# A change to a kernel

A Trainium2 kernel in raw Bass. Each change is traced through the code before it is run; then its result is given, and at the end why.

## The inputs

From the reference program:

~~~python
D_MODEL = 2048
BATCH = 1
SEQ = 256
DEPTH = 1
N_META = 16
BLOCK_Q = 128
D_MIX = D_MODEL
D_ATTN = D_MIX // 2
D_CONV = D_MIX - D_ATTN
ATTN_HEAD_DIM = 128
N_ATTN_HEADS = D_ATTN // ATTN_HEAD_DIM
CONV_GROUP_DIM = 128
N_CONV_GROUPS = D_CONV // CONV_GROUP_DIM
GROUP_DIM = 128
N_GROUPS = D_MIX // GROUP_DIM
CONV_WIDTH = 3
D_FF = -(-8 * D_MODEL // (3 * 256)) * 256
D_IN = 3 * D_ATTN + 3 * D_CONV + N_ATTN_HEADS
EPS = 1e-6
NEG = -1e30
GRID_W = 64
CTX_LEN = 256
MLA_HEADS = 8
MLA_NOPE = 128
MLA_ROPE = 64
MLA_V = 128
MLA_Q_RANK = 512
MLA_KV_RANK = 512
MLA_SCALE = (MLA_NOPE + MLA_ROPE) ** -0.5
ROPE_BASE = 10000.0
NA_HEADS = 4
NA_HEAD_DIM = 128
NA_KH = 8
NA_KW = 16
NA_SCALE = NA_HEAD_DIM ** -0.5
FN_GROUPS = 4
FN_CH = 128
MLA_WIDTH = MLA_HEADS * MLA_V
NA_WIDTH = NA_HEADS * NA_HEAD_DIM
FN_WIDTH = FN_GROUPS * FN_CH
MIX_WIDTH = MLA_WIDTH + NA_WIDTH + FN_WIDTH
IN_SPLITS = (MLA_Q_RANK, MLA_KV_RANK, MLA_ROPE, NA_WIDTH, NA_WIDTH, NA_WIDTH, FN_WIDTH)
def setup_inputs(seed=0):
    out = dict(first_inputs(seed))
    for name, value in second_inputs(seed + 1).items():
        if name != "x":
            out[name + "_2"] = value
    return out
def setup_inputs(seed=0):
    import zlib
    import numpy as np
    out = dict(_drawn_inputs(seed))
    spreads = {}
    factors = {'out_gain': 3.505,
     'norm_ffn': 4.808,
     'final_norm': 2.731,
     'g_attn_2': 8.0,
     'g_ffn_2': 4.315,
     'g_q_2': 8.0,
     'g_kv_2': 8.0,
     'na_rpb_2': 8.0,
     'conv_b_2': 4.97,
     'g_final_2': 2.781}
    for name, (base, spread) in spreads.items():
        noise = np.random.default_rng([zlib.crc32(name.encode()), seed]).standard_normal(out[name].shape)
        drawn = base * np.exp(spread * noise) if base else spread * noise
        out[name] = __import__('jax').numpy.asarray(drawn.astype(out[name].dtype))
    for name, factor in factors.items():
        out[name] = (out[name] * factor).astype(out[name].dtype)
    return out
~~~

## The kernel

This version passes the check below. Parts that the changes do not touch are left out, as marked.

~~~python
from contextlib import ExitStack
import numpy as np
import concourse.bass as bass
from concourse import mybir
F32 = mybir.dt.float32
F32R = mybir.dt.float32r
ALU = mybir.AluOpType
ACT = mybir.ActivationFunctionType
AX_X = mybir.AxisListType.X
P = 128
D = 2048
KT = D // P
NX = 256
NM = 16
N1 = NM + NX
HEADS = 8
# ... lines 17 to 93 left out
for _n, _w in (("norm_mix", 16), ("out_gain", 16), ("norm_ffn", 16), ("final_norm", 16), ("g_attn", 16),
               ("g_ffn", 16), ("g_final", 16), ("g_q", 4), ("g_kv", 4),
               ("b_mod", MOD_TILES), ("conv1", 24), ("conv2_w0", 88), ("conv2_w1", 88), ("conv2_w2", 88),
               ("conv2_b", 88), ("b_f", 1), ("eps", 1), ("one", 1), ("scratch", 1)):
# ... lines 98 to 101 left out
for _n, _w in (("ident", P), ("mean", P), ("causal", 2 * N1)):
# ... lines 103 to 114 left out
def build(nc, tokens, ctx_tokens, cols_d, tables1_d, tables2_d, stream, mod_stream, c_rows, na_bias_d, w_fnet_d, out):
    stack = ExitStack()
    with stack:
        def sem(name):
            return stack.enter_context(nc.semaphore(name))
# ... lines 120 to 224 left out
        ps = stack.enter_context(nc.psum_tensor("ps", [P, 8, 512], F32))
# ... lines 226 to 229 left out
        def col(name, i=0, n=1):
            return cols[:, COLS[name][0] + i:COLS[name][0] + i + n]
# ... lines 232 to 235 left out
        ident, mean = tab("ident"), tab("mean")
# ... lines 237 to 253 left out
        mod_done = sem("mod_done")
        gm_done = sem("gm_done")
        sq_ready, sq_added = sem("sq_ready"), sem("sq_added")
        mix_hi, mix_lo, mix_row, k_scaled = sem("mix_hi"), sem("mix_lo"), sem("mix_row"), sem("k_scaled")
        stat_ready, std_ready, inv_ready, rstd_ready = sem("stat_ready"), sem("std_ready"), sem("inv_ready"), sem("rstd_ready")
        sum_sq, sum_added, tile0_done = sem("sum_sq"), sem("sum_added"), sem("tile0_done")
        gsum_step, rstd_copied, qsq_ready, kvsq_ready = sem("gsum_step"), sem("rstd_copied"), sem("qsq_ready"), sem("kvsq_ready")
        csq_ready, csq_added = sem("csq_ready"), sem("csq_added")
        kvsq_added, qsq_added = sem("kvsq_added"), sem("qsq_added")
        cxn_ready, cx_hi, cx_done = sem("cxn_ready"), sem("cx_hi"), sem("cx_done")
        xn_ready, xs_hi, xs_ready = sem("xn_ready"), sem("xs_hi"), sem("xs_ready")
        x_final = sem("x_final")
        hg_ready = sem("hg_ready")
        hu_hi, hu_ready = sem("hu_hi"), sem("hu_ready")
        meta_zero = sem("meta_zero")
        f_act, f_dve, cq_psum, cq_ready = sem("f_act"), sem("f_dve"), sem("cq_psum"), sem("cq_ready")
        vt_ready, vtok_ready = sem("vt_ready"), sem("vtok_ready")
        s_ready, s_taken, max_ready, exp_ready = sem("s_ready"), sem("s_taken"), sem("max_ready"), sem("exp_ready")
# ... lines 272 to 278 stand in the diff
        na_bias_ready = sem("na_bias_ready")
        fn_a, fn_ab, fn_b, fn_sp, fn_c = sem("fn_a"), sem("fn_ab"), sem("fn_b"), sem("fn_sp"), sem("fn_c")
        y2_hi, y2_ready = sem("y2_hi"), sem("y2_ready")
        s2_ready, s2_half, max2_ready, nmax2_ready = sem("s2_ready"), sem("s2_half"), sem("max2_ready"), sem("nmax2_ready")
        s2_bias = sem("s2_bias")
        exp2_ready, rsum2_ready, p2_ready = sem("exp2_ready"), sem("rsum2_ready"), sem("p2_ready")
        pt2_psum, pt2_ready, o2_ready = sem("pt2_psum"), sem("pt2_ready"), sem("o2_ready")
        kr_step = sem("kr_step")
        rot_psum, rot_step, rope_ready = sem("rot_psum"), sem("rot_step"), sem("rope_ready")
        fin_gained, fin_psum = sem("fin_gained"), sem("fin_psum")
        fin_half = [sem("fin_half0"), sem("fin_half1")]
        out_done = sem("out_done")
        NORMS = {"mix": (N1, KT), "ffn1": (NX, KT), "ctx": (NX, KT), "final1": (NX, KT), "attn2": (NX, KT),
                 "kv": (2 * NX, 4), "q": (NX, 4), "ffn2": (NX, KT), "final2": (NX, KT)}
        NTH = {name: i for i, name in enumerate(NORMS)}
        STAT = {name: NTH[name] - (NTH[name] > NTH["final1"]) for name in NORMS}
        def token_tiles(name):
            n = NORMS[name][0]
            return [(th, min(P, n - th * P)) for th in range(-(-n // P))]
# ... lines 298 to 332 left out
            HID[ly.name], HV[ly.name] = n_hid, n_hv
            if ly.name[:2] == "up":
                n_hid += ly.its * 2
                if ly.name in ("up1s", "up2s") or ly.name[:3] == "up2":
                    n_hv += ly.its * 2
        def run(eng, ly, body):
            if ly.loop:
                with eng.Fori(0, ly.its) as it:
                    body(it)
            else:
                for it in range(ly.its):
                    body(it)
        def ahead(ly, it, hf, j):
            k = ly.base + RING + hf * ly.c + j
            if not ly.loop and k + it * ly.cpi >= N_CHUNKS:
                return None
            if ly.loop:
                return k + it * ly.cpi, k % RING, k // RING + it * (ly.cpi // RING)
# ... lines 351 to 358 stand in the diff
            return tok[:, 190 + 2 * g:190 + 2 * g + 2 * n]
        def ginv(g, n=1):
# ... lines 361 to 372 stand in the diff
            return LY["conv1"].tbase + 4 + n
        def value_bank(g, t):
            return t // 2 if g == 3 else t
        def value_half(g, t):
            return t % 2 * HW if g == 3 else 0
        def score_bank2(hd, qt, local):
            return (4 if hd % 2 == 0 or local else 2) + qt
        def mix_bank2(hd, local):
            if local:
                return 4 if hd == NA_HEADS - 1 else hd % 2
            return hd % 2 if hd < HEADS - 2 else 4 + hd % 2
        def pt_buffer(n):
            return pt2[(n - NA_HEADS) % 2 if n >= NA_HEADS else 0]
        def tiles_done(ly):
            return 1 + (ly.mbase + ly.its * len(ly.dots)) // 2
        block = stack.enter_context(nc.Block())
        @block.sync
        def _(sp_):
# ... lines 391 to 414 left out
            for ly in LAYERS:
                def body(it, ly=ly):
                    for hf in range(ly.halves):
                        for j in range(ly.c):
# ... lines 419 to 427 left out
                            if ly.name == "kv1" and (hf, j) == (1, 2):
                                sp_.dma_start(cbx[:, :, :].rearrange("p a n -> p (a n)"), c_rows[0].partition_broadcast(P))\
# ... lines 430 to 437 left out
                            if ly.name == "conv1" and (hf, j) == (9, 0):
                                sp_.wait_ge(y_ready, HEADS)
                                sp_.dma_start(cbc[:, :, :].rearrange("p a n -> p (a n)"), c_rows[1].partition_broadcast(P))\
# ... lines 441 to 446 left out
            for q in range(4):
                for th in range(2):
                    sp_.wait_ge(fin_half[th], q + 1)
# ... lines 450 to 453 left out
        def _(act):
# ... lines 455 to 463 left out
            def first_taps(ly, it, hf, chunk=None):
                tile0 = HID[ly.name] - HID["up2s"]
                act.wait_ge(chunk_used, (last_chunk(ly, it, hf) if chunk is None else chunk) + 5)
                for t in range(2):
                    c = tile0 + hf * FT + t
                    act.activation(cv[:, t, hf, :], ps[:, 2 * hf + t, 0:NX], ACT.Identity, bias=dcol("conv2_b", it * 2 + c),
                                   scale=dcol("conv2_w1", it * 2 + c)).then_inc(cv_first, 1)
            def load_sqrt():
                act.activation(col("scratch"), col("one"), ACT.Sqrt)
            def token_std(name, bank=4):
                act.wait_ge(stat_ready, STAT[name] + 1)
                for rows, c0, c1 in token_columns(name):
                    src = ps[0:rows, 4:6, 0] if name in ("ffn1", "final1", "ffn2", "final2") else ps[0:rows, bank, c0:c1]
                    ins = act.activation(tok_std(name)[0:rows, c0:c1], src, ACT.Sqrt,
                                         bias=cols[0:rows, COLS["eps"][0]:COLS["eps"][0] + 1])
                ins.then_inc(std_ready, 1)
            def norm_hi(name, dst, shift=None, after=None):
                for k in range(NORMS[name][1]):
# ... lines 482 to 484 left out
                    else:
                        act.activation(dst(k), xn_tile(name, k), ACT.Identity, bias=shift(k)).then_inc(xs_hi, 1)
                    if after is not None:
                        after(k)
            def first_tile(k):
                act.activation(x1(k, 0), h[:, k, :], ACT.Copy, scale=col("norm_mix", k)).then_inc(mix_hi, 1)
# ... lines 491 to 494 left out
            def first_squares(b):
                act.activation(z[:, 32 + 4 * b:36 + 4 * b, :], h[:, 4 * b:4 * b + 4, :], ACT.Square,
# ... lines 497 to 501 left out
            act.activation(gm[:, 0, 0:1], att[:, 0, 0:1], ACT.Square)
# ... lines 503 to 561 left out
            act.activation(fl[0:GR, 1, :], fl[0:GR, 2, :], ACT.Ln, bias=1.0).then_inc(f_act, 1)
# ... lines 563 to 577 left out
                    act.activation(vtok[0:rows, i % 3, 512 * (i // 3):512 * (i // 3) + 512], ps[0:rows, 4 + i % 2, :],
                                   ACT.Copy, scale=tok_inv("mix")[0:rows, i % 3:i % 3 + 1]).then_inc(vtok_ready, 1)
            def exps(hd):
                for qt in range(2):
                    u = 2 * hd + qt
                    act.wait_ge(max_ready, u + 1)
                    act.activation(p1[:, hd % 2, qt, :], p1[:, hd % 2, qt, :], ACT.Exp, bias=att[:, 0, u:u + 1],
                                   accum_out=att[:, 1, u:u + 1]).then_inc(exp_ready, 1)
            def normalised(hd):
                for qt in range(2):
                    u = 2 * hd + qt
                    act.wait_ge(rsum_ready, u + 1)
                    act.activation(p1[:, hd % 2, qt, :], p1[:, hd % 2, qt, :], ACT.Copy, scale=att[:, 2, u:u + 1])\
                       .then_inc(p_ready, 1)
            def take_pt(hd):
                act.wait_ge(pt_psum, hd + 1)
                act.activation(pt1[:, 0:2, :], ps[:, 6, :].rearrange("p (k n) -> p k n", k=2), ACT.Copy)
                act.activation(pt1[0:NM, 2, :], ps[0:NM, 7, 0:NX], ACT.Copy).then_inc(pt_ready, 1)
# ... lines 596 to 604 stand in the diff
                    act.wait_ge(conv_u, g + 1)
                    act.activation(z[:, 40 + g, 0:NX], z[:, 32 + g, NM - 2:N1 - 2], ACT.Copy, scale=col("conv1", g)).then_inc(conv_w0, 1)
            def conv_squares(hf):
                kind, g = conv_half(hf)
                if kind == "b":
# ... lines 610 to 618 stand in the diff
                act.activation(out_, gx[:, b % 2 * 4:b % 2 * 4 + 4, :], ACT.Copy).then_inc(gn_hi, 1)
            conv = LY["conv1"]
# ... lines 621 to 626 stand in the diff
                    conv_first(hf - 1)
                if hf < HEADS:
                    normalised(hf)
# ... lines 630 to 647 stand in the diff
            conv_squares(11)
            def plain_hi(n):
                act.activation(unscaled(n)[:, 0, :], hx[:, n, :], ACT.Copy, scale=col("norm_ffn", n)).then_inc(hu_hi, 1)
            def gained(n):
                act.activation(hg[:, n, :], hx[:, n, :], ACT.Copy, scale=gm[:, 2, n:n + 1]).then_inc(hg_ready, 1)
            def final_gained(n):
                act.activation(hg_final[:, n, :], hx[:, n, :], ACT.Copy, scale=col("g_final", n)).then_inc(fin_gained, 1)
            def residual(ly, sums=False, gain=None, after_first=None):
                def squares(it, hf):
                    n0 = it * ly.tpi + 2 * hf
                    if final_half(ly, it, hf):
                        for t in range(2):
                            act.wait_ge(*tiles_added(ly, n0 + t + 1))
                            if ly.name == "out1":
                                plain_hi(n0 + t)
                            if gain is not None:
                                act.activation(gsqb[:, hf % 2, t, :], hx[:, n0 + t, :], ACT.Square, scale=dcol(gain, n0 + t))
                            act.activation(sqb[:, hf % 2, t, :], hx[:, n0 + t, :], ACT.Square,
# ... lines 666 to 673 left out
                    if gain is not None:
                        for t in range(2):
                            act.activation(gsqb[:, hf % 2, t, :],
                                           hx[:, bass.ds(n0 + t, 1), :].rearrange("p a n -> p (a n)"),
                                           ACT.Square, scale=dcol(gain, n0 + t))
                    act.activation(sqb[:, hf % 2, :, :], hx[:, bass.ds(n0, 2), :], ACT.Square,
# ... lines 680 to 689 left out
                def body(it):
                    for hf in range(ly.halves):
# ... lines 692 to 696 left out
                        if ly.name == "out1" and hf == 2:
                            squares(it, 0)
                        if sums and hf >= 1:
                            squares(it, hf - 1)
# ... lines 701 to 703 left out
                    if sums:
                        squares(it, ly.halves - 1)
# ... lines 706 to 755 left out
                ly = LY["up2" + part]
                def body(it):
                    prepare(ly, it, 0, 0, 3)
                    first_taps(ly, it, 0)
                    prepare(ly, it, 0, 3)
                    prepare(ly, it, 1, 0, 1)
                    for t in range(2):
                        act.wait_ge(bank_free, emptied(ly, it, 0, t))
                        act.activation(sg[:, t, :], cv[:, t, 0, :], ACT.Silu).then_inc(sg_ready, 1)
                    prepare(ly, it, 1, 1, 3)
                    first_taps(ly, it, 1)
                    prepare(ly, it, 1, 3)
                    hidden_hi(ly, it, lambda t: (hv_ready, HV[ly.name] + it * 2 + t + 1))
                run(act, ly, body)
            def ctx_silu(it, hf):
                if hf == 2:
                    silu_rows(cbc, 1)
                if hf == 5:
# ... lines 774 to 780 stand in the diff
            residual(LY["out1"], sums=True, after_first=ctx_silu)
            def ctx_squares(it):
                act.wait_ge(ctx_in, 16 * (it + 1))
                act.wait_ge(csq_added, it + 1)
                act.activation(csq[:, :, :], cx[:, bass.ds(it * 2, 2), :], ACT.Square, scale=KT ** -0.5).then_inc(csq_ready, 1)
            def ctx_square(it, hf):
                if hf == 1:
                    act.wait_ge(ctx_in, 16 * (it + 7))
                    act.wait_ge(csq_added, it + 8)
                    act.activation(csq[:, 0, :], cx[:, bass.ds(it + 12, 1), :].rearrange("p a n -> p (a n)"), ACT.Square,
                                   scale=KT ** -0.5).then_inc(csq_ready, 1)
            plain_part()
            gated1("a", ctx_squares)
            load_sqrt()
            residual(LY["dn1a"], after_first=ctx_square)
            token_std("ctx")
            gated1("b")
            residual(LY["dn1b"])
            gated1("c")
            def ctx_hi(it, hf):
# ... lines 801 to 804 left out
                for t in range(2):
                    ins = act.activation(hs2[:, 1, bass.ds(n0 + t, 1), 0, :].rearrange("p a n -> p (a n)"),
                                         cx[:, bass.ds(n0 + t, 1), :].rearrange("p a n -> p (a n)"), ACT.Identity,
                                         bias=modx[:, bass.ds(n0 + t + M_SHIFT1, 1)])
# ... lines 809 to 814 left out
            act.activation(tok_std("attn2")[:, 0:2], tok[:, 74:76], ACT.Sqrt, bias=col("eps")).then_inc(std_ready, 1)
# ... lines 816 to 823 left out
            act.activation(kvsq[:, :, :], zj[:, 0:4, :], ACT.Square, scale=0.5).then_inc(kvsq_ready, 1)
            plain(LY["kr"])
            def latents(it, hf):
                if (it, hf) == (0, 1):
                    token_std("kv")
                if (it, hf) == (1, 0):
# ... lines 830 to 832 left out
                    act.activation(sq[:, 1, 0:4 * NX].rearrange("p (k n) -> p k n", k=4), zx[:, 0:4, :], ACT.Square, scale=0.5)\
# ... lines 834 to 840 left out
            def exps2(first, hd, scale, local):
# ... lines 842 to 847 left out
                for qt in range(2):
# ... lines 849 to 851 left out
                    act.activation(p2[:, hd % 2, qt, :], src, ACT.Exp, bias=att[:, 0, u % 16:u % 16 + 1],
# ... lines 853 to 921 left out
            def ffn2_hi(first, tiles):
                for k in range(first, first + tiles):
                    act.wait_ge(xn_ready, SPLIT["ffn2"] + k + 1)
                    act.activation(hs[:, k, 0, :], hg[:, k, :], ACT.Identity, bias=mod[:, M_SHIFT2 + k:M_SHIFT2 + k + 1]).then_inc(xs_hi, 1)
# ... lines 926 to 953 left out
        def _(pe):
# ... lines 955 to 1010 left out
            def token_stats(name, sums, bank=4, last=True):
                if NTH[name] >= 1:
                    pe.wait_ge(std_ready, NTH[name])
                for th, rows in token_tiles(name):
                    for i, x in enumerate(sums):
                        ins = pe.matmul(ps[0:rows, bank, th:th + 1], x[:, th * P:th * P + rows], mean[:, 0:1],
# ... lines 1017 to 1019 left out
            def spread(name, bank, values=None):
                pe.wait_ge(inv_ready, NTH[name] + 1)
                for th, rows in token_tiles(name):
                    ins = pe.matmul(ps[:, bank, th * P:th * P + rows], (tok_inv(name) if values is None else values)[0:rows, th:th + 1].to_broadcast([rows, P]),
                                    ident[0:rows, 0:rows], start=True, stop=True)
                ins.then_inc(rstd_ready, 1)
            def residual_stats(name, norm, gain=False, before_last=None):
# ... lines 1027 to 1032 left out
                for i in range(last + 1):
# ... lines 1034 to 1037 left out
                    for total, part, c0 in kinds:
                        x = total[:, i, :] if i < tiles else part[:, 1, i - tiles, :]
                        for th in range(2):
                            ins = pe.matmul(ps[:, 4 + c0 + th, 0:1], x[:, th * P:th * P + P], mean[:, 0:1],
# ... lines 1042 to 1113 left out
                    if n == 12:
                        gates_by_token()
            def scores(hd):
                row = pick[:, hd:hd + 1].to_broadcast([P, P])
                if hd == 0:
                    pe.wait_ge(f_dve, 9)
                pe.wait_ge(bank_free, LY["q1"].tbase + 4 + hd + 1)
                pe.wait_ge(k_scaled, 2)
                for qt in range(2):
                    q0 = NM + qt * P
                    if hd == 0:
                        pe.wait_ge(cq_ready, 1)
                    else:
                        pe.wait_ge(s_taken, 2 * (hd - 1) + qt + 1)
                    s = ps[:, 4 + qt, 0:N1]
                    pe.matmul(s, z[:, 16 + hd, q0:q0 + P], z[:, hd, :], start=True, stop=False)
                    pe.matmul(s, row, flr[:, 0, :], start=False, stop=True).then_inc(s_ready, 1)
            def transposed(hd):
# ... lines 1132 to 1137 stand in the diff
                                     p1[:, hd % 2, qt, kt * P:kt * P + P], ident)
                    ins = pe.transpose(ps[0:NM, 7, qt * P:qt * P + P], p1[:, hd % 2, qt, 2 * P:N1], ident)
                ins.then_inc(pt_psum, 1)
            def mix(hd):
                pe.wait_ge(pt_ready, hd + 1)
                for kt in range(3):
# ... lines 1144 to 1191 stand in the diff
                conv_piece(hf, 3)
            def project(ly, xs, x_ready=None):
                def body(it):
                    for hf in range(ly.halves):
                        triple(ly, it, hf, NX, xs, x_ready if hf == 0 else None)
                run(pe, ly, body)
            def pair_of(x):
                return lambda kt: (x[:, kt, 0, :], x[:, kt, 1, :])
            def opener(bank, x):
                pe.matmul(ps[:, bank, :].rearrange("p (a n) -> p a n", a=2), x[:, 0, 0:P], x, start=True, stop=True)
            def out_piece(hf, j, turn):
                piece(LY["out1"], 0, hf, j, NX, lambda kt: (ys(kt)[:, 0, :], ys(kt)[:, 1, :]),
                      (lambda kt: (gn_ready, kt // 4 + 1)) if hf < 2 else None, turn=turn)
# ... lines 1205 to 1214 stand in the diff
                        opener(7, ysh[:, 0])
                    out_piece(hf, j, 4 * hf + j)
            def first_norm(j):
                if j == 1:
                    residual_stats("out1", "ffn1")
                if j == 2:
                    spread("ffn1", 5)
                    opener(7, unscaled(0))
            ly = LY["up1s"]
            for it in range(ly.its):
                for hf in range(ly.halves):
                    triple(ly, it, hf, NX, lambda kt: (unscaled(kt)[:, 0, :], unscaled(kt)[:, 1, :]),
                           (lambda kt: (hu_ready, kt + 1)) if it == 0 and hf == 0 else None,
                           after_chunk=first_norm if it == 0 and hf == 0 else None)
            def gated_part(tag, part, first_tile):
                project(LY["up" + tag + part], pair_of(hs), lambda kt: (xs_ready, first_tile + kt + 1))
            def down_part(tag, part):
                up = LY["up" + tag + ("s" if part == "a" else part)]
# ... lines 1233 to 1457 left out
            def by_token_final(first, tiles):
                for k in range(first, first + tiles):
                    pe.wait_ge(fin_gained, k + 1)
                    for th in range(2):
                        ins = pe.transpose(ps[:, OUT_BANKS[k // 4][th], k % 4 * P:k % 4 * P + P],
                                           hg_final[:, k, th * P:th * P + P], ident)
# ... lines 1464 to 1475 left out
        def _(dve):
# ... lines 1477 to 1484 left out
            def mod_dot(ly, it, m):
# ... lines 1486 to 1510 left out
                bias = cols[:, bass.ds(tile + COLS["b_mod"][0], 1)]
                dve.wait_ge(wm_used, n + 3)
                if not x_only:
                    dve.wait_ge(ctx_dot, nc_ + 1)
                    dve.scalar_tensor_tensor(modx[:, bass.ds(tile, 1)], mp[:, 1, 0:1], mp[:, 1, 1:2], bias, ALU.add, ALU.add)
                dve.scalar_tensor_tensor(mod[:, bass.ds(tile, 1)], mine[:, 0:1], mine[:, 1:2], bias, ALU.add, ALU.add)\
# ... lines 1517 to 1534 left out
            def token_inv(name):
                dve.wait_ge(std_ready, NTH[name] + 1)
                for rows, c0, c1 in token_columns(name):
                    ins = dve.reciprocal(tok_inv(name)[0:rows, c0:c1], tok_std(name)[0:rows, c0:c1])
# ... lines 1539 to 1570 left out
            def first_lo_tile(k):
                dve.wait_ge(mix_hi, k + 1)
                dve.scalar_tensor_tensor(x1(k, 1), h[:, k, :], col("norm_mix", k), x1(k, 0).bitcast(F32),
# ... lines 1574 to 1594 left out
            split_lo(1, 1)
            first_rest(1)
            split_lo(2, 2)
            split_lo(3, 3)
            first_rest(2)
            prepare(kv, 0, 0, 0, 1)
            first_rest(3)
            prepare(kv, 0, 0, 1)
            prepare(kv, 0, 1)
            prepare(kv, 0, 2, 0, 1)
            dve.wait_ge(sq_ready, 2)
            add_squares(32, 36, 4)
            prepare(kv, 0, 2, 1, 2)
            dve.wait_ge(sq_ready, 4)
            add_squares(40, 44, 4)
            prepare(kv, 0, 2, 2, 3)
            dve.wait_ge(sq_added, 2)
            add_squares(32, 40, 4)
            dve.wait_ge(sq_added, 3)
# ... lines 1614 to 1619 stand in the diff
            prepare(kv, 0, 3, 0, 3)
            token_inv("mix")
            prepare(kv, 0, 3, 3)
            for hf in range(4, kv.halves):
                prepare(kv, 0, hf)
                if hf == 4:
                    dve.wait_ge(mix_row, 1)
                    dve.wait_ge(bank_free, 4 + 2 * 4)
                    scale_k(0)
                if hf == 5:
                    scale_k(4)
            prepare(LY["f1"], 0, 0)
            dve.wait_ge(chunk_used, last_chunk(LY["f1"], 0, 0) + 5)
            dve.tensor_copy(fl[0:32, 0, :], ps[32:GR, 6, 0:N1]).then_inc(f_dve, 1)
            dve.tensor_copy(fl[32:GR, 0, :], ps[0:32, 6, 0:N1]).then_inc(f_dve, 1)
            dve.wait_ge(f_dve, 2)
            dve.tensor_tensor(fl[0:GR, 0, :], ps[0:GR, 6, 0:N1], fl[0:GR, 0, :], ALU.add).then_inc(f_dve, 1)
            dve.wait_ge(f_dve, 3)
            dve.tensor_tensor(fl[0:GR, 0, :], fl[0:GR, 0, :], mix_r[0:GR, :], ALU.mult).then_inc(f_dve, 1)
# ... lines 1639 to 1681 left out
            def conv_taps(hf):
# ... lines 1683 to 1685 left out
                dve.scalar_tensor_tensor(dst, z[:, 32 + g, NM - 1:N1 - 1], col("conv1", 8 + g), dst, ALU.mult, ALU.add)\
                   .then_inc(conv_step, 1)
                dve.wait_ge(conv_step, 3 * g + 1)
                dve.scalar_tensor_tensor(dst, z[:, 32 + g, NM:N1], col("conv1", 16 + g), dst, ALU.mult, ALU.add)\
# ... lines 1690 to 1694 left out
                dve.wait_ge(chunk_used, last_chunk(LY["conv1"], 0, hf) + 5)
                for t in range(2):
                    dve.wait_ge(conv_step, 3 * (g + t) + 3)
                    dve.tensor_tensor(z[:, 24 + g + t, NM:N1], ps[:, (2 * hf + t) % 4, 2:NX + 2], z[:, 40 + g + t, 0:NX],
                                      ALU.mult).then_inc(bank_free, 1)
            def masked(hd):
                for qt in range(2):
                    u = 2 * hd + qt
                    dve.wait_ge(s_ready, u + 1)
                    dve.scalar_tensor_tensor(p1[:, hd % 2, qt, :], ps[:, 4 + qt, 0:N1],
                                             cq[:, qt, hd:hd + 1], causal[:, qt, :], ALU.add, ALU.add).then_inc(s_taken, 1)
                for qt in range(2):
                    u = 2 * hd + qt
                    dve.wait_ge(s_taken, u + 1)
                    dve.tensor_reduce(att[:, 0, u:u + 1], p1[:, hd % 2, qt, :], AX_X, ALU.max, negate=True)\
                       .then_inc(max_ready, 1)
            def inverse_sums(hd):
                for qt in range(2):
# ... lines 1713 to 1726 stand in the diff
                part = ysh[:, 4 * b:4 * b + 4] if b < 2 else ysc[:, 4 * b - 8:4 * b - 4]
                dve.wait_ge(gn_hi, b + 1)
                dve.tensor_tensor(part[:, :, 1, :], gx[:, b % 2 * 4:b % 2 * 4 + 4, :], part[:, :, 0, :].bitcast(F32),
                                  ALU.subtract).then_inc(gn_ready, 1)
            conv = LY["conv1"]
            for hf in range(conv.halves):
                if hf >= 1:
                    if conv_half(hf - 1)[0] == "u":
                        conv_input(hf - 1)
                    else:
                        conv_output(hf - 1)
                if hf < HEADS:
# ... lines 1739 to 1744 stand in the diff
                if hf >= 1 and conv_half(hf - 1)[0] == "u":
                    conv_taps(hf - 1)
# ... lines 1747 to 1762 stand in the diff
            prepare(conv, 0, 11, 3)
            def plain_lo(n):
                dve.wait_ge(hu_hi, n + 1)
                dve.scalar_tensor_tensor(unscaled(n)[:, 1, :], hx[:, n, :], col("norm_ffn", n), unscaled(n)[:, 0, :].bitcast(F32),
                                         ALU.mult, ALU.subtract).then_inc(hu_ready, 1)
            def residual(ly, gate=None, sums=False, gsums=False, before=None, after=None, free=None):
                halves = ly.its * ly.halves
                def add_tiles(it, hf, last):
                    if final_half(ly, it, hf):
                        dve.wait_ge(tile0_done, list(SUMS).index(ly.name) + 1)
                    else:
                        dve.wait_ge(chunk_used, last + 5)
                    for t in range(2):
                        if t == 1:
                            dve.wait_ge(chunk_used, last + 5)
                        n = it * ly.tpi + 2 * hf + t
                        hk = h[:, bass.ds(n, 1), NM:N1].rearrange("p a n -> p (a n)")
                        made = ps[:, (2 * hf + t) % 4, 0:NX]
                        if gate is None:
                            dve.tensor_tensor(hk, made, hk, ALU.add).then_inc(bank_free, 1)
                        else:
                            dve.scalar_tensor_tensor(hk, made, mod[:, bass.ds(gate + n, 1)], hk, ALU.mult, ALU.add)\
                               .then_inc(bank_free, 1)
                def first_two(it):
                    gn_apply(8, 4)
# ... lines 1788 to 1794 stand in the diff
                    gn_rest(3)
                    clear_sums()
                    add_last(0, 1)
                    prepare(ly, it, 0, 3)
                    prepare(ly, it, 1, 0, 2)
                    add_tiles(it, 0, ly.base + 6)
                    prepare(ly, it, 1, 2, 3)
                    add_tiles(it, 1, ly.base + 7)
                    prepare(ly, it, 1, 3)
                def body(it):
                    for hf in range(ly.halves):
                        if ly.name == "out1" and hf < 2:
                            if hf == 1:
                                first_two(it)
                            continue
                        if before is not None:
                            before(it, hf)
                        prepare(ly, it, hf, 0, 1)
# ... lines 1813 to 1875 left out
            def ffn1_scaled(b):
                if b >= 1:
                    dve.wait_ge(xs_ready, 4 * b)
                for k in range(4 * b, 4 * b + 4):
                    dve.scalar_tensor_tensor(ffn1_rows(k), hx[:, k, :], col("norm_ffn", k), ps[:, 5, 0:NX], ALU.mult, ALU.mult)\
# ... lines 1881 to 1952 left out
            dve.scalar_tensor_tensor(gm[:, 1, :], modx[:, M_SCALE1:M_SCALE1 + KT], 1.0, col("g_attn", 0, KT), ALU.add, ALU.mult)\
               .then_inc(gm_done, 1)
            dve.scalar_tensor_tensor(gm[:, 0, :], mod[:, M_SCALE1:M_SCALE1 + KT], 1.0, col("g_attn", 0, KT), ALU.add, ALU.mult)\
               .then_inc(gm_done, 1)
            dve.wait_ge(gm_done, 2)
            dve.tensor_tensor(gm[:, 0, :], gm[:, 0, :], col("final_norm", 0, KT), ALU.mult).then_inc(gm_done, 1)
            dve.wait_ge(rstd_ready, NTH["ctx"] + 1)
            def one(x, n):
                return x[:, bass.ds(n, 1), :].rearrange("p a n -> p (a n)")
            def ctx_scale(it, hf):
                for t in range(2):
                    n = it * LY["dn1b"].tpi + 2 * hf + t
                    ins = dve.scalar_tensor_tensor(one(cx, n), one(cx, n), gm[:, 1, bass.ds(n, 1)], ps[:, 6, 0:NX],
# ... lines 1966 to 1970 left out
            def ctx_lo(it, hf):
# ... lines 1972 to 1974 left out
                for t in range(2):
                    n = it * LY["dn1c"].tpi + 2 * hf + t
                    part = hs2[:, 1, bass.ds(n, 1), :, :].rearrange("p a b n -> p (a b) n")
                    ins = dve.scalar_tensor_tensor(part[:, 1, :], one(cx, n), modx[:, bass.ds(n + M_SHIFT1, 1)], part[:, 0, :].bitcast(F32),
# ... lines 1979 to 1994 left out
            def scale_x(first, tiles):
                dve.wait_ge(rstd_ready, NTH["attn2"] + 1)
                for k in range(first, first + tiles):
                    dve.scalar_tensor_tensor(hx[:, k, :], hx[:, k, :], col("final_norm", k), ps[:, 5, 0:NX], ALU.mult, ALU.mult)\
# ... lines 1999 to 2024 left out
            def latent_scaled(name, src, rs):
                for k in range(4):
                    dve.scalar_tensor_tensor(src[:, k, :], src[:, k, :], col("g_" + name, k), rs, ALU.mult, ALU.mult)\
# ... lines 2028 to 2055 left out
            dve.scalar_tensor_tensor(gm[:, 2, :], mod[:, M_SCALE2:M_SCALE2 + KT], 1.0, col("g_ffn", 0, KT), ALU.add, ALU.mult)\
# ... lines 2057 to 2078 left out
            def normalised2(first, hd):
                for qt in range(2):
                    u = 2 * (first + hd) + qt
                    dve.wait_ge(exp2_ready, u + 1)
                    dve.reciprocal(att[:, 2, u % 16:u % 16 + 1], att[:, 1, u % 16:u % 16 + 1]).then_inc(rsum2_ready, 1)
# ... lines 2084 to 2263 left out
def tables():
    t = {"ident": np.eye(P), "mean": np.full((P, P), 1 / P)}
# ... lines 2266 to 2286 left out
    first = np.clip(w - 8, 0, 48)
# ... lines 2288 to 2291 left out
def kernel(**inputs):
# ... lines 2293 to 2354 left out
    packed = [columns(vectors[n]) if n in vectors else b_f if n == "b_f" else np.full((P, 1), {"eps": EPS, "one": 1.0, "scratch": 0.0}[n], np.float32)
# ... lines 2356 to 2360 left out
    bias = np.stack([toeplitz[:, 7 - r:11 - r] for r in range(4)], 1)
    na_bias = bias.reshape(NA_HEADS, 2, 2, 4, 64, 64).transpose(2, 4, 0, 1, 3, 5).reshape(P, NA_HEADS, 2, NX)
# ... lines 2363 to 2376 left out
    for name in arrays:
        arrays[name] = np.ascontiguousarray(arrays[name])
        args.append(nc.dram_tensor("in_" + name, arrays[name].shape, F32, kind="ExternalInput").ap())
    args.append(nc.dram_tensor("out_tokens", (2, P, D), F32, kind="ExternalOutput").ap())
# ... lines 2381 to 2383 left out
~~~

## The check

Each version is built for the chip and then run in the instruction-level simulator with its race detector on. The run must end, and the outputs must be finite and agree with the reference within bounds. A version can fail by a data race, a semaphore race, a deadlock, NaN or inf, wrong values, a read of memory that it has not written, or a refusal by the build. The simulator fills memory that was never written with NaN and refuses most reads of bytes that still belong to an earlier tile. The race detector takes semaphore waits and drains, with what follows from them, as order. Queue order serves between TensorE's matmuls and transposes, except in the row-tile case below; on another engine it does not order a compute instruction's write after an earlier compute instruction's read, whatever the distance. It also counts as data races, when nothing orders them, two engines on one PSUM bank and 32-partition quadrant, reads included; two matmuls from different row tiles of one tiling mode into one bank and quadrant; and two Pool instructions in which different Q7 cores both read or both write the same 16 partitions, the cores being counted from each operand's start partition. A wait on an engine's compute instruction covers its earlier compute instructions. Most reads of SBUF or PSUM bytes last written under another tensor's name are refused, padding included.

## Change 1, to the kernel above

~~~diff
--- before.py
+++ after.py
@@ -272,7 +272,9 @@
         rsum_ready, p_ready = sem("rsum_ready"), sem("p_ready")
         pt_psum, pt_ready, o_ready, y_ready = sem("pt_psum"), sem("pt_ready"), sem("o_ready"), sem("y_ready")
         conv_u, conv_w0, conv_step, conv_sq = sem("conv_u"), sem("conv_w0"), sem("conv_step"), sem("conv_sq")
-        gn_stat, conv_stat, gn_std, gn_r, gn_bc = sem("gn_stat"), sem("conv_stat"), sem("gn_std"), sem("gn_r"), sem("gn_bc")
+        gn_stat, conv_stat, gn_std, gn_r, gn_last = sem("gn_stat"), sem("conv_stat"), sem("gn_std"), sem("gn_r"), sem("gn_last")
+        gn_one = sem("gn_one")
+        gn_out, gn_bc = [sem("gn_out0"), sem("gn_out1")], [sem("gn_bc0"), sem("gn_bc1"), sem("gn_bc2")]
         gn_y, gn_hi, gn_ready = sem("gn_y"), sem("gn_hi"), sem("gn_ready")
         sg_ready, hv_ready, hid_hi, hid_ready = sem("sg_ready"), sem("hv_ready"), sem("hid_hi"), sem("hid_ready")
         cv_first, cv_step, rstd_kept = sem("cv_first"), sem("cv_step"), sem("rstd_kept")
@@ -351,8 +353,15 @@
             return k + it * ly.cpi, (k + it * ly.cpi) % RING, (k + it * ly.cpi) // RING
         def last_chunk(ly, it, hf):
             return ly.base + (hf + 1) * ly.c - 1 + it * ly.cpi
-        def head_sq(hd):
-            return z[:, 46 + hd % 2, 0:NX]
+        GN_GROUPS = (6, 8)
+        GN_READS = ((0, 6), (6, 2), (8, 6))
+        gn_lines = [nc.dram_tensor(f"gn_lines{b}", (GN_GROUPS[b], NX), F32, kind="Internal").ap() for b in range(2)]
+        def gn_tiles(g, n=1):
+            return z[:, (8 if g < 8 else 32) + g:(8 if g < 8 else 32) + g + n, 0:NX]
+        def gn_means(b):
+            return ps[:, 6 - b, 0:NX]
+        def gn_line(b):
+            return z[0:GN_GROUPS[b], 32 + b, 0:NX]
         def gstat(g, n=1):
             return ps[:, 4, 480 + 2 * g:480 + 2 * g + 2 * n]
         def gstd(g, n=1):
@@ -361,12 +370,10 @@
             return tok[:, 222 + 2 * g:222 + 2 * g + 2 * n]
         def conv_half(hf):
             return ("b", 2 * (hf // 3)) if hf % 3 == 2 else ("u", 2 * (hf // 3) + hf % 3)
-        def gn_bank(g):
-            if g < 8:
-                return 5 + g // 2 if g < 6 else 5
-            return {8: 6, 10: 7, 12: 5, 14: 4}[g - g % 2]
         def gn_row(g):
-            return ps[:, gn_bank(g), g % 2 * NX:g % 2 * NX + NX]
+            if g >= 14:
+                return ps[:, 4, g % 2 * NX:g % 2 * NX + NX]
+            return gn_tiles(g)[:, 0, :]
         def ys(g):
             return ysh[:, g] if g < 8 else ysc[:, g - 8]
         def conv_freed(n):
@@ -596,9 +603,7 @@
             def take_y(hd):
                 act.wait_ge(o_ready, hd + 1)
                 act.activation(z[:, 16 + hd, NM:N1], ps[:, 7, NX:2 * NX], ACT.Copy)
-                if hd >= 2:
-                    act.wait_ge(gn_stat, hd - 1)
-                act.activation(head_sq(hd), ps[:, 7, NX:2 * NX], ACT.Square).then_inc(y_ready, 1)
+                act.activation(z[:, 8 + hd, 0:NX], ps[:, 7, NX:2 * NX], ACT.Square).then_inc(y_ready, 1)
             def conv_first(hf):
                 kind, g = conv_half(hf)
                 if kind == "u":
@@ -610,9 +615,21 @@
                     for t in range(2):
                         act.wait_ge(bank_free, conv_freed(2 * hf + t + 1))
                         act.activation(z[:, 40 + g + t, 0:NX], z[:, 24 + g + t, NM:N1], ACT.Square).then_inc(conv_sq, 1)
-            def gn_root(first, groups, stat):
-                act.wait_ge(*stat)
-                act.activation(gstd(first, groups), gstat(first, groups), ACT.Sqrt, bias=col("eps")).then_inc(gn_std, 1)
+            def gn_root(b):
+                n = GN_GROUPS[b]
+                act.wait_ge(gn_stat, b + 1)
+                act.activation(gn_line(b), gn_means(b)[0:n], ACT.Sqrt, bias=col("eps")[0:n]).then_inc(gn_std, 1)
+            def gn_write(b):
+                act.wait_ge(gn_r, b + 1)
+                act.dma_start(gn_lines[b], gn_line(b)).then_inc(gn_out[b], 16)
+            def gn_read(k):
+                first, n = GN_READS[k]
+                b = min(k, 1)
+                act.wait_ge(gn_out[b], 16)
+                act.dma_start(gn_tiles(first, n), gn_lines[b][first - 6 * b:first - 6 * b + n].partition_broadcast(P)).then_inc(gn_bc[k], 16)
+            def gn_root_last():
+                act.wait_ge(conv_stat, 2)
+                act.activation(gstd(14, 2), gstat(14, 2), ACT.Sqrt, bias=col("eps")).then_inc(gn_std, 1)
             def gn_high(b):
                 act.wait_ge(gn_y, 4 * b + 4)
                 out_ = ysh[:, 4 * b:4 * b + 4, 0, :] if b < 2 else ysc[:, 4 * b - 8:4 * b - 4, 0, :]
@@ -621,6 +638,8 @@
             for hf in range(conv.halves):
                 if hf >= 1:
                     prepare(conv, 0, hf - 1, 3)
+                if hf == 10:
+                    gn_write(1)
                 if hf < HEADS:
                     exps(hf)
                 if hf >= 1:
@@ -630,18 +649,25 @@
                 prepare(conv, 0, hf, 0, 1)
                 if hf >= 1:
                     conv_squares(hf - 1)
+                if hf == HEADS:
+                    gn_write(0)
                 if hf == 10:
                     gn_high(0)
+                if hf == 7:
+                    gn_root(0)
                 prepare(conv, 0, hf, 1, 2)
                 if hf < HEADS:
                     take_pt(hf)
                 if hf == HEADS:
-                    gn_root(0, HEADS, (gn_stat, HEADS))
+                    gn_read(0)
                 if hf == 10:
-                    gn_root(HEADS, 6, (conv_stat, 6))
+                    gn_read(1)
+                    gn_read(2)
                 prepare(conv, 0, hf, 2, 3)
                 if hf < HEADS:
                     take_y(hf)
+                if hf == 9:
+                    gn_root(1)
                 if hf == 11:
                     gn_high(1)
             prepare(conv, 0, 11, 3)
@@ -774,7 +800,7 @@
                     load_sqrt()
             gn_high(2)
             prepare(LY["out1"], 0, 0, 0, 2)
-            gn_root(14, 2, (conv_stat, 8))
+            gn_root_last()
             prepare(LY["out1"], 0, 0, 2)
             gn_high(3)
             prepare(LY["out1"], 0, 1)
@@ -1132,6 +1158,8 @@
                 pe.wait_ge(p_ready, 2 * hd + 2)
                 if hd >= 1:
                     pe.wait_ge(y_ready, hd)
+                if hd == 7:
+                    pe.wait_ge(gn_std, 1)
                 for qt in range(2):
                     for kt in range(2):
                         pe.transpose(ps[:, 6, kt * NX + qt * P:kt * NX + qt * P + P],
@@ -1144,48 +1172,45 @@
                     ins = pe.matmul(ps[:, 7, NX:2 * NX], vtok[:, kt, hd * P:hd * P + P], pt1[:, kt, :],
                                     start=kt == 0, stop=kt == 2)
                 ins.then_inc(o_ready, 1)
-            def group_stats(g, squares):
-                for th in range(2):
-                    ins = pe.matmul(gstat(g)[:, th:th + 1], squares[:, th * P:th * P + P], mean[:, 0:1], start=True, stop=True)
-                return ins
-            def head_stats(hd):
-                pe.wait_ge(y_ready, hd + 1)
-                pe.wait_ge(s_taken, min(2 * hd + 3, 2 * HEADS))
-                group_stats(hd, head_sq(hd)).then_inc(gn_stat, 1)
-            def conv_stats(g):
-                for t in range(2):
-                    pe.wait_ge(conv_sq, g + t + 1)
-                    group_stats(HEADS + g + t, z[:, 40 + g + t, 0:NX]).then_inc(conv_stat, 1)
-            def gn_spread(first, groups):
-                for g in range(first, first + groups):
+            def group_stats(b):
+                if b == 0:
+                    pe.wait_ge(gn_one, 3)
+                    pe.wait_ge(y_ready, 6)
+                else:
+                    pe.wait_ge(y_ready, HEADS)
+                    pe.wait_ge(conv_sq, 6)
+                    pe.wait_ge(s_taken, 2 * HEADS)
+                n = GN_GROUPS[b]
+                for r in range(n):
+                    one = z[:, 30, 7 - r:7 + P - r]
+                    ins = pe.matmul(gn_means(b), one, gn_tiles(6 * b + r)[:, 0, :], start=r == 0, stop=r == n - 1)
+                ins.then_inc(gn_stat, 1)
+            def last_stats():
+                for g in (14, 15):
+                    pe.wait_ge(conv_sq, g - 7)
+                    for th in range(2):
+                        ins = pe.matmul(gstat(g)[:, th:th + 1], z[:, 32 + g, th * P:th * P + P], mean[:, 0:1], start=True, stop=True)
+                    ins.then_inc(conv_stat, 1)
+            def last_spread():
+                pe.wait_ge(gn_r, 3)
+                for g in (14, 15):
                     for th in range(2):
                         ins = pe.matmul(gn_row(g)[:, th * P:th * P + P], ginv(g)[:, th:th + 1].to_broadcast([P, P]), ident,
                                         start=True, stop=True)
-                    if g % 2:
-                        ins.then_inc(gn_bc, 1)
+                ins.then_inc(gn_last, 1)
             def conv_piece(hf, j):
                 piece(LY["conv1"], 0, hf, j, NX + 2, lambda kt: (x1((kt + 4) % KT, 0, NM - 2), x1((kt + 4) % KT, 1, NM - 2)))
             for hf in range(LY["conv1"].halves):
                 if hf < HEADS:
                     scores(hf)
                 conv_piece(hf, 0)
-                if 1 <= hf <= HEADS:
-                    head_stats(hf - 1)
-                if hf in (4, 7, 10):
-                    conv_stats(2 * (hf // 3) - 2)
-                if hf == 9:
-                    pe.wait_ge(gn_r, 1)
-                    gn_spread(0, 6)
-                if hf == 10:
-                    pe.wait_ge(gn_y, 2)
-                    gn_spread(6, 2)
-                if hf == 11:
-                    pe.wait_ge(gn_r, 2)
-                    pe.wait_ge(gn_y, 8)
-                    gn_spread(8, 6)
+                if hf == 7:
+                    group_stats(0)
                 conv_piece(hf, 1)
                 if hf < HEADS:
                     transposed(hf)
+                if hf == 9:
+                    group_stats(1)
                 conv_piece(hf, 2)
                 if hf < HEADS:
                     mix(hf)
@@ -1205,10 +1230,9 @@
             for turn, (hf, j) in enumerate(OUT_ORDER):
                 out_piece(hf, j, turn)
                 if turn == 1:
-                    conv_stats(6)
+                    last_stats()
                 if turn == 3:
-                    pe.wait_ge(gn_r, 3)
-                    gn_spread(14, 2)
+                    last_spread()
             for hf in range(2, LY["out1"].halves):
                 for j in range(4):
                     if (hf, j) == (2, 1):
@@ -1614,6 +1638,9 @@
             add_squares(32, 34, 2)
             dve.wait_ge(sq_added, 4)
             add_squares(32, 33, 1)
+            dve.memset(z[:, 30, 0:7], 0.0).then_inc(gn_one, 1)
+            dve.memset(z[:, 30, 7:8], 1.0 / P).then_inc(gn_one, 1)
+            dve.memset(z[:, 30, 8:7 + P], 0.0).then_inc(gn_one, 1)
             dve.memset(vtok[:, 2, :], 0.0).then_inc(meta_zero, 1)
             dve.memset(pt1[:, 2, :], 0.0).then_inc(meta_zero, 1)
             prepare(kv, 0, 2, 3)
@@ -1713,14 +1740,20 @@
                     u = 2 * hd + qt
                     dve.wait_ge(exp_ready, u + 1)
                     dve.reciprocal(att[:, 2, u:u + 1], att[:, 1, u:u + 1]).then_inc(rsum_ready, 1)
-            def gn_inverse(n, first, groups):
-                dve.wait_ge(gn_std, n + 1)
-                dve.reciprocal(ginv(first, groups), gstd(first, groups)).then_inc(gn_r, 1)
+            def gn_inverse(b):
+                dve.wait_ge(gn_std, b + 1)
+                dve.reciprocal(gn_line(b), gn_line(b)).then_inc(gn_r, 1)
+            def gn_inverse_last():
+                dve.wait_ge(gn_std, 3)
+                dve.reciprocal(ginv(14, 2), gstd(14, 2)).then_inc(gn_r, 1)
             def gn_apply(first, groups):
                 for g in range(first, first + groups):
                     if g >= 8:
                         dve.wait_ge(gn_ready, g // 4 - 1)
-                    dve.wait_ge(gn_bc, g // 2 + 1)
+                    if g >= 14:
+                        dve.wait_ge(gn_last, 1)
+                    else:
+                        dve.wait_ge(gn_bc[0 if g < 6 else 1 if g < 8 else 2], 16)
                     dve.scalar_tensor_tensor(gx[:, g % 8, :], z[:, 16 + g, NM:N1], col("out_gain", g),
                                              gn_row(g), ALU.mult, ALU.mult).then_inc(gn_y, 1)
             def gn_rest(b):
@@ -1739,6 +1772,8 @@
                     masked(hf)
                 if hf >= 1:
                     prepare(conv, 0, hf - 1, 3)
+                if hf == 10:
+                    gn_inverse(1)
                 if hf < HEADS:
                     inverse_sums(hf)
                 prepare(conv, 0, hf, 0, 1)
@@ -1747,16 +1782,15 @@
                 if hf == 9:
                     gn_apply(0, 4)
                 if hf == 10:
+                    gn_rest(0)
+                if hf == 11:
                     gn_apply(6, 2)
-                    gn_rest(0)
                 prepare(conv, 0, hf, 1, 2)
                 if hf == 9:
                     gn_apply(4, 2)
                 prepare(conv, 0, hf, 2, 3)
-                if hf == HEADS:
-                    gn_inverse(0, 0, HEADS)
-                if hf == 10:
-                    gn_inverse(1, HEADS, 6)
+                if hf == 7:
+                    gn_inverse(0)
                 if hf == 11:
                     gn_rest(1)
             conv_output(11)
@@ -1788,7 +1822,7 @@
                     prepare(ly, it, 0, 0, 1)
                     gn_rest(2)
                     prepare(ly, it, 0, 1, 2)
-                    gn_inverse(2, 14, 2)
+                    gn_inverse_last()
                     gn_apply(12, 2)
                     prepare(ly, it, 0, 2, 3)
                     gn_apply(14, 2)
~~~

### Trace

1. Hunks in order.
 - Semaphores: `gn_bc` becomes three, `gn_out` two; `gn_one` and `gn_last` are added.
 - Helpers: `head_sq` and `gn_bank` go. `gn_tiles` names z 8..15 and 40..47, `gn_means(b)` bank 6 or 5, `gn_line(b)` z 32 or 33 on 6 or 8 partitions, and `gn_lines` two DRAM tensors.
 - ACT: squares go to z[8+hd]; `gn_root`, `gn_write`, `gn_read` and `gn_root_last` appear at halves 7 to 10 and in out1.
 - PE: `transposed(7)` gains a wait; `group_stats` runs at halves 7 and 9; `last_stats` and `last_spread` serve groups 14 and 15.
 - DVE: three memsets into z 30; `gn_inverse` moves to halves 7 and 10; `gn_apply(6,2)` moves to half 11; `gn_bc` waits are per DMA.

2. Selector values. z[:,30,0:135] is zero except column 7, which holds 1/128. `one = z[:, 30, 7 - r:7 + P - r]` is 7:135 for r=0, 4:132 for r=3 and 0:128 for r=7. Column 7 falls on stationary column r, so output row r is the mean of tile r over partitions and adds zero elsewhere. Start is set at r=0 only, over all 128 partitions and 256 columns, so the later adds find their written bits set, as the Trainium skill's PSUM page describes. All 135 columns are written, and `gn_one` reaches 3 before the first read.

3. Does anything overwrite z 30 early? Conv output writes `z[:, 24 + g + t, NM:N1]`. Pairs g=0,2,4 write 24..29; g=6 writes 30 and 31 in `conv_output(11)`. That waits for the last conv chunk, behind `group_stats(1)` on PE. Its overwrite therefore follows the read. Initial squares occupy z 32..47, K/V z 0..15 and Q z 16..23.

4. Square tiles. `take_y` writes z[8+hd,0:256], the old V tile. `o_ready` is raised by PE after the mix, which uses vtok; the transposes that filled vtok precede conv1 on PE. For b=0, r=0..5 reads groups 0..5 (z 8..13) after `y_ready` 6. For b=1, r=0..7 reads groups 6..13: z 14, 15 and 40..45, after `y_ready` 8 and `conv_sq` 6. Every tile has its full 256 columns written. The removed `gn_stat` wait in `take_y` protected only the two-slot z 46/47 buffer, which no longer holds head squares.

5. Bank 6 at half 7. Could means collide with `take_pt(6)` reading it? PE ran `mix(6)`, which waits `pt_ready` 7, so that read is over. `gn_root(0)` reads rows 0:6 after `gn_stat` 1. Then `transposed(7)` overwrites bank 6, but `pe.wait_ge(gn_std, 1)` stands before it. Closed in both directions.

6. Is that wait a cycle? ACT half 7 does `prepare` 3 of half 6, exps, `conv_first(6)`, normalised, `prepare` 0, then `gn_root(0)`, all before `take_pt(7)`. PE does piece 0, `group_stats(0)`, piece 1, `transposed(7)`. The root needs only PE work preceding the transpose. DVE reaches `gn_inverse(0)` after its third prepare, and PE does not wait for that result. No cycle.

7. Bank 5 at half 9. `s_taken` 16 means DVE has finished both score banks for head 7. `gn_root(1)` comes after ACT's prepare 2 of half 9; DVE inverts at half 10 and raises `gn_r` to 2. ACT's half 10 begins with prepare (9,3), then `gn_write(1)`. `conv_sq` 6 comes from `conv_squares(8)`, which ACT reaches after prepare (9,0), needing only piece (9,0). The stats stand after piece (9,1), so this also advances.

8. Line buffers z 32 and 33 once held conv inputs g=0,1. Are old readers finished? `conv_taps(0)` and `(1)` precede `conv_output(2)` on DVE; `conv_squares(2)` on ACT waits for its `bank_free`. The write at half 7 is ordered. PE does not read these tiles in conv1. The in-place reciprocal waits `gn_std` and covers the same 6 or 8 partitions.

9. DMA chain. `gn_write(0)` waits `gn_r` 1 and raises `gn_out[0]` to 16; `gn_read(0)` waits 16 before reading DRAM. Second trip: `gn_r` 2, `gn_out[1]`, then reads of lines 0:2 to z 14..15 and 2:8 to z 40..45. First trip sends lines 0:6 to z 8..13. Slices give [128,6,256], [128,2,256] and [128,6,256] on both sides. The completion wait is what the Trainium skill's DMA page requires between dependent DMAs. Each DMA has its own completion semaphore, so increments cannot mix.

10. Do the broadcasts overwrite squares still needed? ACT passed `gn_stat` b+1 in `gn_root`, after every PE read of those tiles; conv taps had already finished before squaring. `conv_first(9)`, `conv_first(10)` and `conv_squares(11)` write z 46 and 47 only, and touch none of 40..45. ACT's own earlier square writes are ordered through PE and back.

11. DVE uses. `gn_apply(0,4)` at half 9 waits `gn_bc[0]` 16; groups 6,7 wait on [1] at half 11; groups 8..13 on [2]. `gn_y` reaches 6 in half 9 and 8 in half 11. ACT `gn_high(0)` at half 10 needs 4; `gn_high(1)` at the end of half 11 needs 8. `gn_rest(0)` at half 10 precedes any reuse of gx slots 0..3, and groups 8 and 12 wait `gn_ready` 1 and 2. The new SBUF operand starts at partition 0 like the other one.

12. Last pair. `conv_sq` 7 and 8 match `g - 7`; `conv_stat` ends at 2; `gn_std` 3 and `gn_r` 3 are the third increments. `last_spread` fills bank 4 columns 0:512, over the stats in 508:512, but `gn_r` 3 follows ACT's read of them. `gn_last` 1 precedes DVE's read. The scores in bank 4 ended before `s_taken` 16, already awaited.

13. Removed `head_stats(7)` waited `y_ready` 8, which also kept bank 7 safe for `opener(7)`; `group_stats(1)` waits for the same value. The placement of ysh, ysc, gx and cbc lies in omitted lines; an overlap with z 8..15 cannot be inferred.

14. Weighing: no printed place fails. The riskiest new access is the bank 6 statistic between two heads' transposes, closed by `pe.wait_ge(gn_std, 1)`; next is the broadcast over z 8..13, closed by `gn_stat` and `gn_out`. The forecast is a pass, with hidden aliasing as the remaining doubt.

Verdict before the run: it passes the check (chance of passing: 77 in 100).

### Result

The version passed the check. It also gave the right result on a Trainium2 chip.

## Why change 1 passed

A near version failed with a data race:

~~~text
PsumBankConflict: PSUM bank conflict (core 0): PE WRITE(ps) and the earlier DVE READ(ps) both use PSUM bank 4, partitions 0-31, and nothing orders them: the earlier instruction is DVE instruction #269 and engine PE is only synchronized with DVE instructions through #260.
[cut]
~~~

From that version to this one:

~~~diff
--- before.py
+++ after.py
@@ -360,5 +360,5 @@
             return z[:, (8 if g < 8 else 32) + g:(8 if g < 8 else 32) + g + n, 0:NX]
         def gn_means(b):
-            return ps[:, 4:6, N1:N1 + P] if b == 0 else ps[:, 5, 0:NX].rearrange("p (a n) -> p a n", a=2)
+            return ps[:, 6 - b, 0:NX]
         def gn_line(b):
             return z[0:GN_GROUPS[b], 32 + b, 0:NX]
@@ -619,5 +619,5 @@
                 n = GN_GROUPS[b]
                 act.wait_ge(gn_stat, b + 1)
-                act.activation(gn_line(b).rearrange("p (a n) -> p a n", a=2), gn_means(b)[0:n], ACT.Sqrt, bias=col("eps")[0:n]).then_inc(gn_std, 1)
+                act.activation(gn_line(b), gn_means(b)[0:n], ACT.Sqrt, bias=col("eps")[0:n]).then_inc(gn_std, 1)
             def gn_write(b):
                 act.wait_ge(gn_r, b + 1)
@@ -654,9 +654,9 @@
                 if hf == 10:
                     gn_high(0)
+                if hf == 7:
+                    gn_root(0)
                 prepare(conv, 0, hf, 1, 2)
                 if hf < HEADS:
                     take_pt(hf)
-                if hf == 7:
-                    gn_root(0)
                 if hf == HEADS:
                     gn_read(0)
@@ -1159,4 +1159,6 @@
                 if hd >= 1:
                     pe.wait_ge(y_ready, hd)
+                if hd == 7:
+                    pe.wait_ge(gn_std, 1)
                 for qt in range(2):
                     for kt in range(2):
@@ -1182,7 +1184,5 @@
                 for r in range(n):
                     one = z[:, 30, 7 - r:7 + P - r]
-                    for th in range(2):
-                        ins = pe.matmul(gn_means(b)[:, th, :], one, gn_tiles(6 * b + r)[:, 0, th * P:th * P + P],
-                                        start=r == 0, stop=r == n - 1)
+                    ins = pe.matmul(gn_means(b), one, gn_tiles(6 * b + r)[:, 0, :], start=r == 0, stop=r == n - 1)
                 ins.then_inc(gn_stat, 1)
             def last_stats():
~~~

Half 7 is the weak point. There PE writes the first means while head 7's scores are still in use.

In the near version `gn_means(0)` was `ps[:, 4:6, N1:N1 + P]`. `group_stats(0)` waits only for `gn_one` 3 and `y_ready` 6. Earlier, `scores(7)` waits for `s_taken` 13 and 14, which cover `masked(6)` and not `masked(7)`. The message reports a PE write against DVE read #269 in bank 4, with PE ordered only through #260. The read is likely `masked(7)` at qt=0. Disjoint columns do not help: the PSUM page's rule is per bank and quadrant. In the kernel before the change, `head_stats(6)` also wrote bank 4, behind `s_taken` 15.

This version uses `ps[:, 6 - b, 0:NX]`, so b=0 uses bank 6. That bank's last reader, `take_pt(6)`, is covered by `pt_ready` 7 in `mix(6)`. `gn_root(0)` now precedes `take_pt(7)`, and `pe.wait_ge(gn_std, 1)` keeps `transposed(7)` from overwriting the means or meeting the ACT read. For b=1, bank 5 is safe through `s_taken` 16.

The rule comes from the skill page and the message; the order comes from the code. Removing only the `gn_std` wait is not run.

The trace in hindsight. Steps 5 to 7 decided it: bank 6 is free after `pt_ready` 7, the root's read ends before `gn_std` 1, no cycle arises, and bank 5 waits for `s_taken` 16. 

Some statements rest on left-out lines: the "old V tile" and the vtok transposes in step 4, the prepare order in steps 6 and 7, "PE does not read these tiles" in step 8, and the placement of ysh, ysc, gx and cbc in step 13. The pass shows no fault from these in the simulator, and the separate chip run gave the right result. The trace did not ask why the first means avoid bank 4, which is what the near version shows.

To carry over. When a statistic moves to another PSUM bank and its old waits are removed, list every engine still using that bank and 32-partition quadrant at that turn, whatever the columns, and find the semaphore value that covers its last read.
